# A change to a kernel

A Trainium2 kernel in raw Bass. Each change is traced through the code before it is run; then its result is given, and at the end why.

## The inputs

From the reference program:

~~~python
D_MODEL = 1024
BATCH = 1
SEQ = 512
DEPTH = 2
DEC_BATCH = 8
DEC_SEQ = 4
PAST_LEN = 4096
PAGE_SIZE = 128
N_MIXERS = 2
N_RET_LAYERS = (DEPTH + 1) // 2
N_DN_LAYERS = DEPTH // 2
RET_HEADS = 4
RET_DK = D_MODEL // RET_HEADS
RET_DV = 2 * RET_DK
RET_QW = RET_HEADS * RET_DK
RET_VW = RET_HEADS * RET_DV
RET_IN = 2 * RET_QW + 2 * RET_VW
RET_CHUNK = 128
DN_QK_HEADS = 8
DN_V_HEADS = 16
DN_DK = 128
DN_DV = 128
DN_QW = DN_QK_HEADS * DN_DK
DN_VW = DN_V_HEADS * DN_DV
DN_CONV_CH = 2 * DN_QW + DN_VW
DN_IN = DN_CONV_CH + DN_VW + 2 * DN_V_HEADS
DN_CONV_W = 4
DN_CHUNK = 64
N_EXPERTS = 16
N_GROUPS = 4
EXPERTS_PER_GROUP = N_EXPERTS // N_GROUPS
TOP_K = 2
GROUP_SCORE_K = 2
D_EXPERT = D_MODEL // 4
N_MOD = 6
ALPHA = (2.0 * DEPTH) ** 0.25
BETA_INIT = (8.0 * DEPTH) ** -0.25
LN_EPS = 1e-5
F32 = jnp.float32
kernel_name = "hybrid_retention_gdn_groupmoe_step"
~~~

The reference program's inputs, by name, type and shape:

~~~text
x_prompt: float32 [1, 512, 1024]
x_sample: float32 [8, 4, 1024]
state_ret: float32 [1, 8, 4, 256, 512]
state_dn: float32 [1, 8, 16, 128, 128]
state_conv: float32 [1, 8, 3, 4096]
c_prompt: float32 [1, 1024]
c_sample: float32 [8, 1024]
w_ada: float32 [2, 1024, 6144]
b_ada: float32 [2, 6144]
ln_g: float32 [2, 2, 1024]
ln_b: float32 [2, 2, 1024]
ret_w_in: float32 [1, 1024, 6144]
ret_gn_g: float32 [1, 512]
ret_w_out: float32 [1, 2048, 1024]
dn_w_in: float32 [1, 1024, 6176]
dn_conv_w: float32 [1, 4, 4096]
dn_a_log: float32 [1, 16]
dn_dt_bias: float32 [1, 16]
dn_norm_g: float32 [1, 128]
dn_w_out: float32 [1, 2048, 1024]
router_w: float32 [1024, 16]
router_b: float32 [16]
moe_w_gu: float32 [2, 16, 1024, 512]
moe_w_down: float32 [2, 16, 256, 1024]
~~~

## The kernel

This version passes the check below. Parts that the changes do not touch are left out, as marked.

~~~python
from contextlib import ExitStack
import numpy as np
import concourse.bass as bass
from concourse import mybir
F32 = mybir.dt.float32
I32 = mybir.dt.int32
U32 = mybir.dt.uint32
ALU = mybir.AluOpType
ACT = mybir.ActivationFunctionType
AX = mybir.AxisListType
P = 128
D = 1024
KD = D // P
SEQ, DECB, DECL = 512, 8, 4
NPT = SEQ // P
NS = DECB * DECL
NTOK = SEQ + NS
NT = NPT + 1
NMOD = 6
MODW = NMOD * D
W = 512
HEADS = 4
DK, DV = 256, 512
NE = 16
DE = 256
RING = 3
# ... lines 27 to 29 left out
MAXT = (2 * NTOK) // P + NE
# ... lines 31 to 35 left out
class Chain:
    def __init__(self, eng, sem):
        self.eng, self.sem, self.n = eng, sem, 0
    def mark(self, ins):
        self.n += 1
        ins.then_inc(self.sem, 1)
        return self.n
    def __call__(self, ins):
        self.mark(ins)
        self.eng.wait_ge(self.sem, self.n)
class Core:
# ... lines 47 to 53 stand in the diff
        self.ring = self.sb(ctx, "ring", [P, RING, KD, W])
        self.ps = [ctx.enter_context(nc.psum_tensor(f"bank{i}", [P, W], F32)) for i in range(8)]
# ... lines 56 to 83 stand in the diff
    def __enter__(self):
        return self
    def sem(self, name):
        s = self.core.nc.alloc_semaphore(f"{self.name}_{name}")
        self.sems.append(s)
        return s
    def pool_sem(self, name):
        return self.core.nc.alloc_semaphore(f"{self.name}_{name}")
    def sb(self, name, shape, dt=F32):
        return self.core.sb(self.ctx, f"{self.name}_{name}", shape, dt)
    def __exit__(self, *exc):
        if exc[0] is None:
# ... lines 96 to 103 left out
            self.ctx.close()
        return False
def setup_and_modulation(core):
    nc, d = core.nc, core.dram
# ... lines 108 to 205 stand in the diff
    sp.dma_start(to[0:NS, 1, :], d["mod"][1:1 + DECB, cols].unsqueeze(1).broadcast_to([DECB, DECL, D])
                 ).then_inc(sem, 16)
def sample_parts(pe, core, bank, w):
    for k in range(KD):
        j = k % 4
        last = pe.matmul(bank[NS * j:NS * (j + 1), :], core.hT[:, k, SEQ:NTOK], core.ring[:, w % RING, k, :],
                         start=(k < 4), stop=(k >= 4), skip_group_check=True)
# ... lines 213 to 216 left out
        last = pe.transpose(core.ps[banks[k // 4]][:, (k % 4) * n:(k % 4 + 1) * n],
                            src[0:n, k * P:(k + 1) * P], core.ident[0:n, 0:n])
    return last
def keep_turned(act, core, t, banks, done, dst=None):
    n = rows(t)
    for half in range(2):
        to = core.hT[:, 4 * half:4 * half + 4, tok(t)] if dst is None else dst[:, 4 * half:4 * half + 4, 0:n]
        act.activation(to, core.ps[banks[half]][:, 0:4 * n].rearrange("p (k n) -> p k n", k=4),
                       ACT.Copy).then_inc(done, 1)
def first_features(core):
    nc, d = core.nc, core.dram
    with Stage(core, "in") as st:
        x = st.sb("x", [P, NT, D])
        shift, scale = st.sb("shift", [P, 2, D]), st.sb("scale", [P, 2, D])
        x_in, vec_in, steps, h_done, turned, kept = (st.sem(n) for n in (
# ... lines 232 to 261 left out
def retention(core):
    nc, d = core.nc, core.dram
    ps = core.ps
    H = HEADS
    UNITS = 3 * NT
    with Stage(core, "ret") as st:
# ... lines 268 to 289 left out
        parts = st.sb("parts", [P, W])
# ... lines 291 to 297 left out
        def taken(u):
            h, r = u // UNITS, u % UNITS
            if r < 2 * NT:
                return s["vg_taken"], 2 * NT * h + r + 1
            return s["qk_taken"], NT * h + r - 2 * NT + 1
# ... lines 303 to 317 left out
        with nc.Block() as block:
            @block.sync
            def _(sp):
                for to, name in ((cos, "c_cos"), (sin, "c_sin"), (dec, "c_dec"), (qdec, "c_qdec"), (kdec, "c_kdec"),
                                 (sdec, "c_sdec"), (seqmask, "c_seqmask")):
                    sp.dma_start(to[:], d[name]).then_inc(s["consts"], 16)
                sp.dma_start(dec_s[:], d["c_dec_s"]).then_inc(s["consts"], 16)
                sp.dma_start(kdec_s[:], d["c_kdec_s"]).then_inc(s["consts"], 16)
                sp.dma_start(gn[:], d["ret_gn_g"].broadcast_to([P, DV])).then_inc(s["consts"], 16)
                sp.wait_ge(s["zeroed"], 1)
                for i in range(MINT, MAXT):
                    sp.dma_start(d["y_rows"][P * i:P * (i + 1), :], og[:].rearrange("p a n -> p (a n)")
                                 ).then_inc(s["zeros_out"], 16)
                for i in range(MAXT):
# ... lines 332 to 339 stand in the diff
                        sp.wait_ge(s[f"ss_out{n % 2}"], 16 * (n // 2))
                    sp.dma_start(Ss[:, n % 2], d["state_ret"][0, b, h].rearrange("(a p) v -> p a v", p=P)
                                 ).then_inc(s[f"ss_in{n % 2}"], 16)
                def step(what, h, i):
# ... lines 344 to 350 left out
                    if what == "seq":
# ... lines 352 to 355 left out
                                     ).then_inc(s[f"ss_out{n % 2}"], 16)
# ... lines 357 to 363 stand in the diff
            @block.tensor
            def _(pe):
# ... lines 366 to 372 stand in the diff
                        pe.wait_ge(s["parts_kept"], 3 * h + b + 1)
                        pe.matmul(ps[u % 2][0:NS, :], core.fold[:, :], parts[:, :], start=True, stop=True).then_inc(proj, 1)
# ... lines 375 to 381 stand in the diff
                        last = pe.matmul(ps[u % 2][:, :], core.hT[:, k, tok(t)], core.ring[:, w % RING, k, :],
                                         start=(k == 0), stop=(k == KD - 1))
                    last.then_inc(proj, 1)
                def step(what, h, i):
# ... lines 386 to 470 left out
            def _(act):
                act.wait_ge(s["padded"], 2)
                def project(h, b, t, u):
                    if t == NPT - 1:
                        act.wait_ge(s["parts_done"], 3 * h + b + 1)
                        if u > NT:
                            act.wait_ge(proj, u - NPT + 1)
                        if b == 2 and h > 0:
                            act.wait_ge(s["o_ps"], NT * h)
                        act.activation(parts[:, :], ps[(u + 1) % 2][:, :], ACT.Copy).then_inc(s["parts_kept"], 1)
                    if b == 2:
                        return
                    n = rows(t)
                    act.wait_ge(proj, u + 1)
                    if t == 0 and h >= 2:
                        act.wait_ge(s["gated"], NT * (h - 1))
                        act.wait_ge(s["ss_done"], 2 * DECB * (h - 1))
                    dst = (v, gate)[b]
                    act.activation(dst[0:n, h % 2, t, :], ps[u % 2][0:n, :], (ACT.Copy, ACT.Silu)[b]
                                   ).then_inc(s["vg_taken"], 1)
                def step(what, h, i):
# ... lines 492 to 512 left out
            def _(pool):
# ... lines 514 to 519 left out
                def project(h, b, t, u):
                    if b == 1:
                        pool.wait_ge(*taken(u))
                        n = rows(t)
                        pool.tensor_tensor(gate[0:n, h % 2, t, :], gate[0:n, h % 2, t, :], gn[0:n, :],
                                           ALU.mult).then_inc(s["gate_done"], 1)
                def step(what, h, i):
# ... lines 527 to 547 left out
                program(project, step)
            @block.vector
            def _(dve):
# ... lines 551 to 556 stand in the diff
                    x = NT * h + t
                    dve.wait_ge(proj, u + 1)
                    src = ps[u % 2][0:n, :].rearrange("p (g f) -> p g f", f=P)
                    bc = lambda tab: tab[0:n, t, :].unsqueeze(1).broadcast_to([n, 4, P])
                    if h > 0:
                        dve.wait_ge(s["qkT_turned"], x - NT + 1)
                        if t < NPT:
                            dve.wait_ge(s["kd_done"], NPT * (h - 1) + t + 1)
                        else:
                            dve.wait_ge(s["kds_done"], DECB * h)
                    chain.mark(dve.tensor_tensor(turned[0:n], src, bc(cos), ALU.mult))
                    A = turned[0:n].rearrange("p (s e) f -> p s e f", e=2)
                    X = src.rearrange("p (s e) f -> p s e f", e=2)
                    out = qk[0:n, t, :].rearrange("p (s e f) -> p s e f", e=2, f=P)
                    sines = sin[0:n, t, :].unsqueeze(1).broadcast_to([n, 2, P])
                    chain.mark(dve.tensor_tensor(out[:, :, 1, :], X[:, :, 0, :], sines, ALU.mult))
                    dve.tensor_tensor(out[:, :, 0, :], X[:, :, 1, :], sines, ALU.mult).then_inc(s["qk_taken"], 1)
                    dve.wait_ge(*taken(u))
                    dve.wait_ge(s["dsteps"], chain.n)
                    chain.mark(dve.tensor_tensor(out[:, :, 0, :], A[:, :, 0, :], out[:, :, 0, :], ALU.subtract))
                    dve.tensor_tensor(out[:, :, 1, :], A[:, :, 1, :], out[:, :, 1, :], ALU.add).then_inc(s["rot"], 1)
                    dve.wait_ge(s["rot"], x + 1)
                    dve.wait_ge(s["dsteps"], chain.n)
                def step(what, h, i):
# ... lines 581 to 636 left out
                    if what == "norm":
# ... lines 638 to 642 left out
                        if x == 0:
                            dve.wait_ge(s["zeros_out"], 16 * (2 * MAXT - MINT))
# ... lines 645 to 655 left out
        self.g, self.G, self.beta = f("g", NT, 16), f("G", NT, 16), f("beta", NT, 16)
# ... lines 657 to 660 left out
def delta_gates(core, t, masks):
    nc, d, ps = core.nc, core.dram, core.ps
    with Stage(core, "gates") as st:
        wab, ab = st.sb("wab", [P, KD, 32]), st.sb("ab", [P, NT, 32])
# ... lines 665 to 670 stand in the diff
        s = {n: st.sem(n) for n in ("ins", "conv_in", "zeroed", "ab_done", "ab_kept", "x_done", "absd", "exped", "lned", "aled",
                                    "beta_done", "steps", "g_done", "sums_done", "dif_done", "out_done", "rows_done",
                                    "rows_kept", "rows_out", "smp_ps", "smp_kept", "conv_ps", "conv_kept")}
        with nc.Block() as block:
            @block.sync
            def _(sp):
                sp.dma_start(wab[:], d["dn_w_in"][0, :, 6144:6176].rearrange("(k p) n -> p k n", p=P)).then_inc(s["ins"], 16)
# ... lines 678 to 683 stand in the diff
                sp.dma_start(rows28[4:28, :], d["state_conv"][0].rearrange("b r c -> (b r) c")).then_inc(s["conv_in"], 16)
                sp.wait_ge(s["rows_kept"], 2)
                sp.dma_start(d["G_rows"][0:NPT].rearrange("t h n -> h t n"),
# ... lines 687 to 693 stand in the diff
                for i in range(NT):
# ... lines 695 to 707 left out
                                     start=True, stop=True)
# ... lines 709 to 718 stand in the diff
                last.then_inc(s["rows_done"], 1)
# ... lines 720 to 729 left out
            def _(act):
                act.wait_ge(s["ab_done"], 1)
                act.wait_ge(s["zeroed"], 1)
                act.activation(ab[:, 0:NPT, :], ps[0][:, 0:NPT * 32].rearrange("p (t n) -> p t n", n=32), ACT.Copy
                               ).then_inc(s["ab_kept"], 1)
                act.activation(ab[0:NS, NPT, :], ps[0][0:NS, NPT * 32:NT * 32], ACT.Copy).then_inc(s["ab_kept"], 1)
# ... lines 736 to 739 left out
                act.wait_ge(s["ins"], total)
                act.activation(al[:], al[:], ACT.Exp).then_inc(s["aled"], 1)
                act.wait_ge(s["exped"], 1)
                act.activation(e[:], e[:], ACT.Ln, bias=1.0).then_inc(s["lned"], 1)
                act.activation(t.beta[:], ab[:, :, 16:32], ACT.Sigmoid).then_inc(s["beta_done"], 1)
                act.wait_ge(s["conv_ps"], 1)
                for i in range(2):
                    act.activation(t.conv[:, 16 * i:16 * i + 16, :], ps[4 + i][:, 0:448].rearrange("p (c n) -> p c n", n=28),
                                   ACT.Copy).then_inc(s["conv_kept"], 1)
# ... lines 749 to 786 left out
def delta(core, t, masks):
    nc, d, ps = core.nc, core.dram, core.ps
    G = HEADS
    UN = 21
    HALF = NTOK // 2
    PRE = 3 + SEQ + DECB * 7
    NC = NPT
    with Stage(core, "dn") as st:
# ... lines 795 to 802 left out
        T, TT, X = (st.sb(n, [P, 8, NS]) for n in ("T", "TT", "X"))
# ... lines 804 to 871 left out
        def taken(U):
            g, b, c, half = unit(U)
# ... lines 874 to 879 stand in the diff
        def follow(project, step, later=None, late=LATE):
            for item in schedule():
                if item[0] == "mm":
                    if item[2] == KD - 1:
                        project(item[1])
                    if later and item[2] == late and item[1] > 0:
                        later(item[1] - 1)
                else:
                    step(item[0], item[1], item[2] if len(item) > 2 else None)
        with nc.Block() as block:
            @block.sync
            def _(sp):
                sp.dma_start(ng[:], d["dn_norm_g"].broadcast_to([P, P])).then_inc(s["ins"], 16)
                for h in range(4):
                    src = d["G_rows"][NPT].rearrange("(g h) n -> h g n", h=4)[h, :, 0:NS]
                    sp.dma_start(GBs[quad(h)], src.unsqueeze(0).broadcast_to([NS, G, NS])).then_inc(s["gbs_in"], 16)
# ... lines 896 to 902 left out
                def decay_in(x):
                    g, i = x // NC, x % NC
                    sp.dma_start(GB[:, x % 2], d["G_rows"][i:i + 1, 4 * g:4 * g + 4, :].broadcast_to([P, 4, P])
                                 ).then_inc(s[f"gb_in{x % 2}"], 16)
# ... lines 907 to 913 stand in the diff
                        sp.wait_ge(s["d_done"], x + 1)
# ... lines 915 to 931 left out
                        sp.dma_start(oTd[:, 4 * x:4 * x + 4, ROW], oTs[:]).then_inc(s["oTs_out"], 16)
# ... lines 933 to 942 stand in the diff
                sp.wait_ge(s["oTs_out"], 16 * G)
                sp.wait_ge(s["S_out"], 16 * G)
                for j in range(8):
                    sp.wait_ge(s["cv_kept"], j + 1)
                    cols = slice(W * j, W * (j + 1))
                    sp.dma_start(d["conv_p"][0, 0, :, cols], cv[j % 2][0:3, :]).then_inc(s[f"cv_out{j % 2}"], 16)
# ... lines 949 to 953 left out
            def _(pe):
# ... lines 955 to 965 stand in the diff
                                for h in range(4):
                                    mm = pe.matmul(ps[U % 2][quad(h), 0:P], core.hT[:, kk, ROW],
                                                   core.ring[:, w % RING, kk, h * P:(h + 1) * P],
# ... lines 969 to 1196 left out
                def project(U):
                    g, b, c, half = unit(U)
                    act.wait_ge(core.proj_done[1], U + 1)
                    if b == 2:
                        if c < NC:
                            if g:
                                act.wait_ge(s["og_done"], 4 * (NC * (g - 1) + c + 1))
                            act.activation(z[:, c, :], ps[U % 2][:, :], ACT.Silu).then_inc(s["z_taken"], 1)
                        else:
                            if g:
                                act.wait_ge(s["osg_done"], g)
                            act.activation(zs[:, :], ps[U % 2][:, 0:P], ACT.Silu).then_inc(s["z_taken"], 1)
                        return
                    F, r = fc(g, b, c), fc(g, b, c) % 2
                    seqs = pre[:, r, 3 + SEQ:PRE].rearrange("p (b w) -> p b w", w=7)
                    if half == 0:
                        if F >= 2:
                            act.wait_ge(s["conv_done"], F - 1)
                            act.wait_ge(s["cst_done"], F - 1)
                        act.activation(seqs[:, :, 0:3], t.conv[:, channel(g, b, c), 4:28].rearrange("p (b w) -> p b w", w=3),
                                       ACT.Copy).then_inc(s["pre_parts"], 1)
                        act.activation(pre[:, r, 3:3 + HALF], ps[U % 2][:, 0:HALF], ACT.Copy).then_inc(s["pre_parts"], 1)
                        return
                    act.activation(pre[:, r, 3 + HALF:3 + SEQ], ps[U % 2][:, 0:SEQ - HALF], ACT.Copy).then_inc(s["pre_parts"], 1)
                    act.activation(seqs[:, :, 3:7], ps[U % 2][:, SEQ - HALF:HALF].rearrange("p (b w) -> p b w", w=DECL),
                                   ACT.Copy).then_inc(s["pre_parts"], 1)
# ... lines 1223 to 1347 left out
                def project(U):
                    g, b, c, half = unit(U)
                    if b == 2:
                        pool.wait_ge(s["z_taken"], NT * g + c + 1)
                        if c < NC:
                            zz = z[:, c, :].rearrange("p (h f) -> p h f", h=4)
                            pool.tensor_tensor(zz, zz, ng[:, :].unsqueeze(1).broadcast_to([P, 4, P]), ALU.mult
                                               ).then_inc(s["zg_done"], 1)
                        else:
                            pool.tensor_tensor(zs[:, :], zs[:, :], ng[:, :], ALU.mult).then_inc(s["zg_done"], 1)
                    elif half == 1:
                        F, ch = fc(g, b, c), channel(g, b, c)
                        pool.wait_ge(s["conv_done"], F + 1)
                        pool.tensor_copy(t.conv[:, ch, 0:3], pre[:, F % 2, SEQ:SEQ + 3])
                        pool.tensor_copy(t.conv[:, ch, 3:27].rearrange("p (b w) -> p b w", w=3),
                                         pre[:, F % 2, 3 + SEQ:PRE].rearrange("p (b w) -> p b w", w=7)[:, :, 4:7]
                                         ).then_inc(s["cst_done"], 1)
# ... lines 1365 to 1419 left out
            def _(dve):
# ... lines 1421 to 1526 left out
                def solve_step(what, p, l):
# ... lines 1528 to 1555 left out
                    if what == "P" and l == 4:
# ... lines 1557 to 1559 left out
                        for q in range(4):
                            ins = dve.tensor_tensor(TTf[quad(q), b, :, quad(q)], TT[quad(q)], f8(6, quad(q)), ALU.subtract)
# ... lines 1562 to 1642 left out
                def step(what, x, l):
# ... lines 1644 to 1657 stand in the diff
        t16, both, dest, w = f("t16", NT, NE), f("both", NT, NE), f("dest", NT, NE), f("w", 2, NT)
        cmp5, nt, start, t256 = f("cmp5", NE, NT), f("nt", NE), f("start", NE), f("t256", NE, NE)
        end, exp_t, exp_f = f("end", NE), f("exp_t", MAXT, NE), f("exp_f", MAXT + 1)
# ... lines 1661 to 1691 stand in the diff
                dve.tensor_tensor(e[:], logits[:], bc(mx[:], NE), ALU.subtract).then_inc(shifted, 1)
# ... lines 1693 to 1720 left out
                dve.tensor_tensor(both[:], both[:], bc(rowmask[:], NE), ALU.mult).then_inc(both_done, 1)
# ... lines 1722 to 1743 left out
                chain(dve.tensor_scalar(exp_f[:, 0:MAXT], exp_f[:, 0:MAXT], float(NE - 1), None, ALU.min))
                chain(dve.tensor_scalar(exp_t[:, 0:MAXT // 2, 0:1], tiles[:].rearrange("p (a b) -> p a b", b=2)[:, :, 0:1],
                                        end[:, NE - 1:NE], None, ALU.is_lt))
# ... lines 1747 to 1752 stand in the diff
                for t in range(NT):
# ... lines 1754 to 1758 left out
def experts(core, l, plan):
    nc, d, ps = core.nc, core.dram, core.ps
# ... lines 1761 to 1764 left out
    with Stage(core, f"exp{l}") as st:
# ... lines 1766 to 1770 left out
        s = {n: st.sem(n) for n in names}
# ... lines 1772 to 1776 left out
        def tiles(eng, step, first=0):
# ... lines 1778 to 1784 left out
        with nc.Block() as block:
            @block.sync
            def _(sp):
                def step(i, v, p, early):
# ... lines 1789 to 1856 left out
            def _(act):
# ... lines 1858 to 1863 left out
                def step(i, v, p, early):
# ... lines 1865 to 1885 left out
            def _(dve):
                def step(i, v, p, early):
# ... lines 1888 to 1899 left out
            def _(pool):
                pool.sem_inc(s["y_free"], 2)
                last = pool.value_load(plan.experts[0:1, MAXT:MAXT + 1], min_val=1, max_val=MAXT // 2 - 1)
                with pool.Fori(0, last + 1) as p:
                    for v in range(2):
                        pool.wait_ge(s["y_kept_act"], p * 2 + (v + 2))
                        pool.wait_ge(s["y_kept_dve"], p * 2 + (v + 2))
                        pool.dma_start(yr[:, bass.ds(p * 2 + v, 1), :], y[:, v, :]).then_inc(s[f"y_out{v}"], 16)
                        pool.wait_ge(s[f"y_out{v}"], p * 16 + 16)
                        pool.sem_inc(s["y_free"], 1)
def combine(core, l, plan, x_from, x_to, more):
    nc, d, ps = core.nc, core.dram, core.ps
    SLOTS = 3 if more else NT
    with Stage(core, f"comb{l}") as st:
# ... lines 1914 to 1916 left out
        s = {n: st.sem(n) for n in ("steps", "y_used", "weighed", "turned", "kept")}
        for t in range(NT):
            s[f"got{t}"] = st.pool_sem(f"outputs_got{t}")
        with nc.Block() as block:
            @block.sync
            def _(sp):
                r.gates(sp)
                r.load(sp, x_from)
# ... lines 1925 to 1931 stand in the diff
            @block.gpsimd
# ... lines 1933 to 1998 left out
class Residual:
    def __init__(self, core, st, l, half, more):
        self.core, self.l, self.half, self.more = core, l, half, more
# ... lines 2002 to 2017 left out
        for to, name in ((self.g, "ln_g"), (self.b, "ln_b")):
# ... lines 2019 to 2025 left out
    def load(self, sp, source):
        for t in range(NT):
            sp.dma_start(self.x[0:rows(t), t, :], source(t)).then_inc(self.x_in[t], 16)
# ... lines 2029 to 2049 left out
    def fold_vectors(self, dve, chain, spare):
        dve.wait_ge(self.vec_in, self.vec_total)
        for m, n in ((0, P), (1, NS)):
            scale, shift, fold = self.scale[0:n, m, :], self.shift[0:n, m, :], spare[0:n, :]
# ... lines 2054 to 2056 left out
    def join(self, dve, chain, t, pieces, y_taken):
# ... lines 2058 to 2064 left out
        for cols, y, scratch in pieces:
            ins = dve.scalar_tensor_tensor(scratch, self.gate[0:n, m, cols], 1.0, y, ALU.add, ALU.mult)
            if y_taken is None:
                chain(ins)
            else:
                ins.then_inc(y_taken[0], 1)
# ... lines 2071 to 2089 left out
def mixer_end(core, l, oT, x_from, x_to, hk, logits):
    nc, d, ps = core.nc, core.dram, core.ps
    with Stage(core, f"end{l}") as st:
        extra = st.sb("extra", [P, KD, W])
        scratch = st.sb("scratch", [P, 2, W])
        parts = st.sb("parts", [P, 2, W])
        rw = st.sb("rw", [P, KD, NE])
# ... lines 2097 to 2103 stand in the diff
            def _(sp):
# ... lines 2105 to 2113 left out
            def _(pe):
                for j in range(3):
                    pe.wait_ge(*core.arrival(base + j))
# ... lines 2117 to 2158 left out
            def _(dve):
                chain = Chain(dve, s["steps"])
                chain(dve.memset(logits[:], 0.0))
                taken = [s["y_taken"], 0]
# ... lines 2163 to 2192 left out
def constants():
# ... lines 2194 to 2212 left out
    ds = s[None, :] - s[:, None]
    same = (s[None, :] // DECL == s[:, None] // DECL)
# ... lines 2215 to 2227 left out
    c["c_before"] = np.tile((e[None, :] < e[:, None])[None], (P, 1, 1)).astype(f)
    c["c_tiles"] = np.tile(np.arange(MAXT, dtype=f), (P, 1))
    c["c_rowmask"] = np.ones((P, NT), f)
    c["c_rowmask"][NS:, NPT] = 0
    c["c_own"] = own.astype(f)
    c["c_incl"] = (i[:, None] <= i[None, :]).astype(f)
# ... lines 2234 to 2239 stand in the diff
    c["c_own4"] = np.tile(own.astype(f), (4, 1))
# ... lines 2241 to 2244 left out
_NAMES = ["x_prompt", "x_sample", "state_ret", "state_dn", "state_conv", "c_prompt", "c_sample", "w_ada", "b_ada",
          "ln_g", "ln_b", "ret_w_in", "ret_gn_g", "ret_w_out", "dn_w_in", "dn_conv_w", "dn_a_log", "dn_dt_bias",
          "dn_norm_g", "dn_w_out", "router_w", "router_b", "moe_w_gu", "moe_w_down"]
# ... lines 2248 to 2254 stand in the diff
        x = nc.dram_tensor(name + "_rows", [NTOK, D], F32).ap()
        d[name] = lambda t, x=x: x[tok(t), :]
    d["rows"] = nc.dram_tensor("expert_rows", [MAXT * P, D], F32).ap()
# ... lines 2258 to 2274 left out
    with ExitStack() as ctx:
        core = Core(nc, ctx, d)
        core.out_block = lambda l, j: wo[l][:, 8 * (j // 2):8 * (j // 2) + 8, W * (j % 2):W * (j % 2) + W]
# ... lines 2278 to 2283 left out
        with ExitStack() as mid:
            tables = Gates(core, mid)
            masks = {"incl": core.sb(mid, "incl", [P, P]), "incl_s": core.sb(mid, "incl_s", [NS, NS]),
                     "same": core.sb(mid, "same", [NS, NS]), "levels": core.sb(mid, "levels", [P, 5, NS]),
# ... lines 2288 to 2321 left out
def kernel(**inputs):
# ... lines 2323 to 2330 left out
    for name, value in given.items():
        a = _np.ascontiguousarray(value)
        arrays[f"in_{name}_dram"] = a
        args.append(nc.dram_tensor(f"in_{name}_dram", a.shape, _mybir.dt.from_np(a.dtype), kind="ExternalInput").ap())
    outs = []
    for i, (shape, dtype) in enumerate(_OUTS):
        dt = _mybir.dt.from_np(_np.dtype(dtype))
        outs.append(nc.dram_tensor(f"out_{i}_dram", shape, dt, kind="ExternalOutput").ap())
# ... lines 2339 to 2341 left out
~~~

## The check

Each version is built for the chip and then run in the instruction-level simulator with its race detector on. The run must end, and the outputs must be finite and agree with the reference within bounds. A version can fail by a data race, a semaphore race, a deadlock, NaN or inf, wrong values, a read of memory that it has not written, or a refusal by the build. The simulator fills memory that was never written with NaN and refuses most reads of bytes that still belong to an earlier tile.

## Change 1, to the kernel above

~~~diff
--- before.py
+++ after.py
@@ -47,7 +47,6 @@
     def __init__(self, nc, ctx, dram):
         self.nc, self.ctx, self.dram = nc, ctx, dram
         self.ident = self.sb(ctx, "ident", [P, P])
-        self.ones = self.sb(ctx, "ones", [P, P])
         self.fold = self.sb(ctx, "fold", [P, NS])
         self.eps = self.sb(ctx, "eps", [P, 4])
         self.hT = self.sb(ctx, "hT", [P, KD, NTOK])
@@ -56,28 +55,69 @@
         self.landed = [ctx.enter_context(nc.semaphore(f"weights_landed{s}")) for s in range(RING)]
         self.ada_done = ctx.enter_context(nc.semaphore("ada_done"))
         self.proj_done = [ctx.enter_context(nc.semaphore(f"proj_done{l}")) for l in range(2)]
-        self.blocks = [((self.ada_done, w + 1), 1) for w in range(2 * MODW // W)]
-        self.base = [None, None]
+        self.ada_bias, self.ada_kept, self.ada_out = (ctx.enter_context(nc.semaphore(n)) for n in ("ada_bias", "ada_kept", "ada_out"))
+        self.cT = self.sb(ctx, "cT", [P, KD, NS])
+        self.res = self.sb(ctx, "res", [P, P])
+        self.blocks, self.ada_w, self.mix, self.ada_at = [], [], [[], []], [{}, {}]
+        self.loaded = 0
+        def modulation(n):
+            l, cols = n // (MODW // W), slice(W * (n % (MODW // W)), W * (n % (MODW // W)) + W)
+            src = dram["w_ada"][l].rearrange("(k p) n -> p k n", p=P)[:, :, cols]
+            self.ada_w.append(len(self.blocks))
+            self.blocks.append(((self.ada_done, n + 1), [(slice(0, KD), slice(0, W), src)]))
+        for n in range(4):
+            modulation(n)
         for l in range(2):
-            self.base[l] = len(self.blocks)
             for j, pieces in enumerate(dram["mixer_blocks"][l]):
                 n = NT * (j + 1) if l == 0 else 21 * (j // 3) + (8, 16, 21)[j % 3]
+                self.mix[l].append(len(self.blocks))
                 self.blocks.append(((self.proj_done[l], n) if j < 12 else None, pieces))
-        self.next = [b for b in self.base]
+                if 2 - l <= j < 10 - l:
+                    self.ada_at[l][j] = len(self.ada_w)
+                    modulation(len(self.ada_w))
+            if l == 0:
+                for n in range(4):
+                    modulation(len(self.ada_w))
     def sb(self, ctx, name, shape, dt=F32):
         return ctx.enter_context(self.nc.sbuf_tensor(name, shape, dt))
     def arrival(self, w):
-        n = sum(x if isinstance(x, int) else len(x) for _, x in self.blocks[w % RING:w + 1:RING])
+        n = sum(len(pieces) for _, pieces in self.blocks[w % RING:w + 1:RING])
         return self.landed[w % RING], 16 * n
-    def mixer_weights(self, sp, l, count=1):
-        for _ in range(count):
-            w = self.next[l]
-            free = self.blocks[w - RING][0]
+    def load(self, sp, last):
+        while self.loaded <= last:
+            w = self.loaded
+            free = self.blocks[w - RING][0] if w >= RING else None
             if free:
                 sp.wait_ge(*free)
             for chunks, cols, src in self.blocks[w][1]:
                 sp.dma_start(self.ring[:, w % RING, chunks, cols], src).then_inc(self.landed[w % RING], 16)
-            self.next[l] += 1
+            self.loaded += 1
+    def bias_in(self, sp, n, to=None):
+        l, col = n // (MODW // W), W * (n % (MODW // W))
+        if to is None:
+            sp.wait_ge(self.ada_out, 16 * n)
+            to = self.res[:]
+        src = self.dram["b_ada"][l, col:col + W].rearrange("(j o c) -> j o c", j=4, o=1).broadcast_to([4, NS, P])
+        sp.dma_start(to, src).then_inc(self.ada_bias, 16)
+    def modulation_out(self, sp, n, src=None):
+        l, col = n // (MODW // W), W * (n % (MODW // W))
+        sp.wait_ge(self.ada_kept, n + 1)
+        src = self.res[:] if src is None else src
+        to = self.dram["mod"][:, l * MODW + col:l * MODW + col + W].rearrange("r (j c) -> j r c", j=4)
+        sp.dma_start(to, src).then_inc(self.ada_out, 16)
+    def modulate(self, pe, n, bank):
+        w = self.ada_w[n]
+        pe.wait_ge(*self.arrival(w))
+        for k in range(KD):
+            for j in range(4):
+                last = pe.matmul(bank[NS * j:NS * (j + 1), 0:P], self.cT[:, k, :], self.ring[:, w % RING, k, P * j:P * (j + 1)],
+                                 start=(k == 0), stop=(k == KD - 1), skip_group_check=True)
+        last.then_inc(self.ada_done, 1)
+    def keep_modulation(self, dve, n, bank, to=None, last=None):
+        to = self.res[:] if to is None else to
+        dve.wait_ge(self.ada_done, n + 1)
+        dve.wait_ge(self.ada_bias, 16 * ((n if last is None else last) + 1))
+        dve.tensor_tensor(to, bank[:, 0:P], to, ALU.add).then_inc(self.ada_kept, 1)
 class Stage:
     def __init__(self, core, name):
         self.core, self.name, self.sems, self.ctx = core, name, [], ExitStack()
@@ -108,98 +148,52 @@
     with Stage(core, "ada") as st:
         NC = 1 + DECB
         c_rows = st.sb("c_rows", [NC, D])
-        cT = st.sb("cT", [P, KD, 32])
-        parts = st.sb("parts", [P, RING, W])
-        fold = st.sb("fold", [P, NC])
-        mod = st.sb("mod", [NC, 2 * MODW])
-        consts_in, c_in, bias_in = st.sem("consts_in"), st.sem("c_in"), st.sem("bias_in")
+        cT = core.cT
+        res = st.sb("res", [P, 4, P])
+        consts_in, c_in = st.sem("consts_in"), st.sem("c_in")
         zeroed, c_silu, c_turned, cT_ready = st.sem("zeroed"), st.sem("c_silu"), st.sem("c_turned"), st.sem("cT_ready")
-        parts_kept, folded, block_kept = st.sem("parts_kept"), st.sem("folded"), st.sem("block_kept")
-        mod_out = st.sem("mod_out")
-        NB = 2 * MODW // W
-        w_ada = [d["w_ada"][l].rearrange("(k p) n -> p k n", p=P) for l in range(2)]
         with nc.Block() as block:
             @block.sync
             def _(sp):
+                sp.dma_start(c_rows[0:1, :], d["c_prompt"]).then_inc(c_in, 16)
+                sp.dma_start(c_rows[1:NC, :], d["c_sample"]).then_inc(c_in, 16)
                 sp.dma_start(core.ident[:, :], d["c_ident"]).then_inc(consts_in, 16)
-                sp.dma_start(fold[:, :], d["c_fold"]).then_inc(consts_in, 16)
+                core.load(sp, RING - 1)
                 sp.dma_start(core.eps[:, :], d["c_eps"]).then_inc(consts_in, 16)
                 sp.dma_start(core.fold[:, :], d["c_fold4"]).then_inc(consts_in, 16)
-                sp.dma_start(c_rows[0:1, :], d["c_prompt"]).then_inc(c_in, 16)
-                sp.dma_start(c_rows[1:NC, :], d["c_sample"]).then_inc(c_in, 16)
-                for l in range(2):
-                    sp.dma_start(mod[:, l * MODW:(l + 1) * MODW],
-                                 d["b_ada"][l:l + 1, :].broadcast_to([NC, MODW])).then_inc(bias_in, 16)
-                for s in range(RING):
-                    sp.dma_start(core.ring[:, s], w_ada[0][:, :, s * W:(s + 1) * W]).then_inc(core.landed[s], 16)
-                per = MODW // W // RING
-                for l in range(2):
-                    with sp.Fori(1 - l, per) as i:
-                        for s in range(RING):
-                            sp.wait_ge(core.ada_done, i * RING + (l * per * RING + s - RING + 1))
-                            sp.dma_start(core.ring[:, s], w_ada[l][:, :, bass.ds((i * RING + s) * W, W)]
-                                         ).then_inc(core.landed[s], 16)
-                core.mixer_weights(sp, 0, RING)
-                for l in range(2):
-                    sp.wait_ge(block_kept, NB // 2 * (l + 1) + RING)
-                    sp.dma_start(d["mod"][:, l * MODW:(l + 1) * MODW],
-                                 mod[:, l * MODW:(l + 1) * MODW]).then_inc(mod_out, 16)
-                sp.wait_ge(mod_out, 32)
-                sp.wait_ge(consts_in, 64)
+                for n in range(4):
+                    core.bias_in(sp, n, res[:, n, :])
+                core.load(sp, core.mix[0][2])
+                for n in range(4):
+                    core.modulation_out(sp, n, res[:, n, :])
+                sp.wait_ge(core.ada_out, 16 * 4)
+                sp.wait_ge(consts_in, 48)
             @block.gpsimd
             def _(pool):
-                pool.memset(core.ones[:, :], 1.0).then_inc(zeroed, 1)
                 pool.memset(cT[:, :, :], 0.0).then_inc(zeroed, 1)
             @block.scalar
             def _(act):
                 act.wait_ge(c_in, 32)
                 act.activation(c_rows[:, :], c_rows[:, :], ACT.Silu).then_inc(c_silu, 1)
-                act.wait_ge(zeroed, 2)
+                act.wait_ge(zeroed, 1)
                 act.wait_ge(c_turned, 1)
                 act.activation(cT[:, :, 0:NC], core.ps[7][:, 0:KD * NC].rearrange("p (k m) -> p k m", k=KD),
                                ACT.Copy).then_inc(cT_ready, 1)
-                with act.Fori(0, NB // RING) as i:
-                    for s in range(RING):
-                        act.wait_ge(core.ada_done, i * RING + (s + 1))
-                        act.activation(parts[:, s, :], core.ps[s][:, :], ACT.Copy).then_inc(parts_kept, 1)
             @block.tensor
             def _(pe):
-                pe.wait_ge(consts_in, 64)
+                pe.wait_ge(consts_in, 48)
                 pe.wait_ge(c_silu, 1)
                 for k in range(KD):
                     last = pe.transpose(core.ps[7][:, k * NC:(k + 1) * NC], c_rows[:, k * P:(k + 1) * P],
                                         core.ident[0:NC, 0:NC])
                 last.then_inc(c_turned, 1)
                 pe.wait_ge(cT_ready, 1)
-                def products(i, s):
-                    pe.wait_ge(core.landed[s], i * 16 + 16)
-                    for k in range(KD):
-                        j = k % 4
-                        last = pe.matmul(core.ps[s][32 * j:32 * j + 32, :], cT[:, k, :], core.ring[:, s, k, :],
-                                         start=(k < 4), stop=(k >= 4), skip_group_check=True)
-                    last.then_inc(core.ada_done, 1)
-                def fold_up(i, s):
-                    pe.wait_ge(parts_kept, i * RING + (s + 1))
-                    pe.wait_ge(block_kept, i * RING + RING)
-                    pe.matmul(core.ps[RING + s][0:NC, :], fold[:, :], parts[:, s, :],
-                              start=True, stop=True).then_inc(folded, 1)
-                with pe.Fori(0, NB // RING) as i:
-                    products(i, 0)
-                    products(i, 1)
-                    fold_up(i, 0)
-                    products(i, 2)
-                    fold_up(i, 1)
-                    fold_up(i, 2)
+                for n in range(4):
+                    core.modulate(pe, n, core.ps[n])
             @block.vector
             def _(dve):
-                dve.sem_inc(block_kept, RING)
-                dve.wait_ge(bias_in, 32)
-                with dve.Fori(0, NB // RING) as i:
-                    for s in range(RING):
-                        dve.wait_ge(folded, i * RING + (s + 1))
-                        cols = bass.ds((i * RING + s) * W, W)
-                        dve.tensor_tensor(mod[:, cols], core.ps[RING + s][0:NC, :], mod[:, cols],
-                                          ALU.add).then_inc(block_kept, 1)
+                for n in range(4):
+                    core.keep_modulation(dve, n, core.ps[n], res[:, n, :], 3)
 def vectors_in(sp, d, l, part, to, sem):
     cols = slice(l * MODW + part * D, l * MODW + (part + 1) * D)
     sp.dma_start(to[:, 0, :], d["mod"][0:1, cols].broadcast_to([P, D])).then_inc(sem, 16)
@@ -332,8 +326,13 @@
                     sp.dma_start(d["rows"][P * i:P * (i + 1), :], og[:].rearrange("p a n -> p (a n)")
                                  ).then_inc(s["zeros_out"], 16)
                 def project(h, b, t, u):
-                    if t == 0 and (h, b) != (0, 0):
-                        core.mixer_weights(sp, 0)
+                    j = 3 * h + b
+                    if t == 0 and j:
+                        core.load(sp, core.mix[0][j] + RING - 1)
+                    if j in core.ada_at[0] and t == 0:
+                        core.bias_in(sp, core.ada_at[0][j])
+                    if j in core.ada_at[0] and t == NPT:
+                        core.modulation_out(sp, core.ada_at[0][j])
                 def state_in(h, b):
                     n = DECB * h + b
                     if n >= 2:
@@ -357,7 +356,8 @@
                         if n + 2 < DECB * H:
                             state_in((n + 2) // DECB, (n + 2) % DECB)
                 program(project, step)
-                core.mixer_weights(sp, 0)
+                core.load(sp, core.mix[0][14])
+                sp.wait_ge(core.ada_out, 16 * 12)
                 sp.wait_ge(s["s_out"], 16 * H)
                 for k in range(2):
                     sp.wait_ge(s[f"ss_out{k}"], 16 * H * DECB // 2)
@@ -366,7 +366,8 @@
                 pe.wait_ge(s["consts"], 160)
                 pe.wait_ge(s["padded"], 2)
                 def project(h, b, t, u):
-                    w = core.base[0] + 3 * h + b
+                    w = core.mix[0][3 * h + b]
+                    n = core.ada_at[0].get(3 * h + b)
                     if t == 0:
                         pe.wait_ge(*core.arrival(w))
                     if t == NPT:
@@ -375,7 +376,12 @@
                         return
                     if u >= 2:
                         pe.wait_ge(*taken(u - 2))
+                    if n is not None and t == NPT - 1:
+                        pe.wait_ge(core.ada_kept, n + 1)
                     for k in range(KD):
+                        if n is not None and t == NPT - 2 and k == KD // 2:
+                            pe.wait_ge(*taken(u - 1))
+                            core.modulate(pe, n, ps[(u + 1) % 2])
                         if t == NPT - 1 and k == KD // 2:
                             pe.wait_ge(*taken(u - 1))
                             sample_parts(pe, core, ps[(u + 1) % 2], w).then_inc(s["parts_done"], 1)
@@ -551,6 +557,8 @@
                 chain = Chain(dve, s["dsteps"])
                 dve.wait_ge(s["consts"], 160)
                 def project(h, b, t, u):
+                    if t == NPT - 2 and 3 * h + b in core.ada_at[0]:
+                        core.keep_modulation(dve, core.ada_at[0][3 * h + b], ps[(u + 1) % 2])
                     if b != 2:
                         return
                     n = rows(t)
@@ -665,6 +673,7 @@
         dt, al, rowmask = st.sb("dt", [P, 16]), st.sb("al", [P, 16]), st.sb("rowmask", [P, NT])
         x, e = st.sb("x", [P, NT, 16]), st.sb("e", [P, NT, 16])
         gseq = st.sb("gseq", [NS, DECB, 16])
+        ones = st.sb("ones", [P, P])
         gT = st.sb("gT", [16, NTOK])
         tri, tri_s, same = masks["incl"], masks["incl_s"], masks["same"]
         rows28 = st.sb("rows28", [28, 4096])
@@ -678,6 +687,7 @@
                 sp.dma_start(dt[:], d["dn_dt_bias"].broadcast_to([P, 16])).then_inc(s["ins"], 16)
                 sp.dma_start(al[:], d["dn_a_log"].broadcast_to([P, 16])).then_inc(s["ins"], 16)
                 sp.dma_start(rowmask[:], d["c_rowmask"]).then_inc(s["ins"], 16)
+                sp.dma_start(ones[:], d["c_ones"]).then_inc(s["ins"], 16)
                 for name, to in masks.items():
                     sp.dma_start(to[:], d["c_" + name]).then_inc(s["ins"], 16)
                 sp.dma_start(rows28[0:4, :], d["dn_conv_w"][0]).then_inc(s["conv_in"], 16)
@@ -687,7 +697,7 @@
                              gT[:, 0:SEQ].rearrange("h (t n) -> h t n", n=P)).then_inc(s["rows_out"], 16)
                 sp.dma_start(d["G_rows"][NPT, :, 0:NS], gT[:, SEQ:NTOK]).then_inc(s["rows_out"], 16)
                 sp.wait_ge(s["rows_out"], 32)
-            total = 16 * (4 + len(masks))
+            total = 16 * (5 + len(masks))
             @block.tensor
             def _(pe):
                 pe.wait_ge(s["ins"], total)
@@ -709,10 +719,10 @@
                 last.then_inc(s["sums_done"], 1)
                 for i in range(NT):
                     n = rows(i)
-                    last = pe.matmul(ps[2][0:n, i * 16:(i + 1) * 16], core.ones[:, :] if i < NPT else same[:, :], t.g[0:n, i, :],
+                    last = pe.matmul(ps[2][0:n, i * 16:(i + 1) * 16], ones[:, :] if i < NPT else same[:, :], t.g[0:n, i, :],
                                      start=True, stop=True)
                 last.then_inc(s["sums_done"], 1)
-                pe.matmul(ps[3][:, 0:P], core.ones[0:NS, :], gseq[:].rearrange("p b h -> p (b h)"),
+                pe.matmul(ps[3][:, 0:P], ones[0:NS, :], gseq[:].rearrange("p b h -> p (b h)"),
                           start=True, stop=True).then_inc(s["sums_done"], 1)
                 for i in range(NPT):
                     last = pe.matmul(ps[6][0:16, i * P:(i + 1) * P], t.g[:, i, :], tri[:, :], start=True, stop=True)
@@ -874,6 +884,7 @@
             if b == 2:
                 return s["z_taken"], NT * g + c + 1
             return s["pre_parts"], 4 * fc(g, b, c) + 2 + 2 * half
+        ada = {UN * (j // 3) + (0, 8, 16)[j % 3] + 3: n for j, n in core.ada_at[1].items()}
         LATE = 3
         ROW = slice(SEQ, NTOK)
         quad = lambda q: slice(NS * q, NS * (q + 1))
@@ -907,7 +918,7 @@
                 decay_in(0)
                 decay_in(1)
                 state_in(0)
-                first = {UN * g + u: j for g in range(G) for j, u in enumerate((0, 8, 16))}
+                first = {UN * g + u: 3 * g + j for g in range(G) for j, u in enumerate((0, 8, 16))}
                 def step(what, x, h):
                     g, i = x // NC, x % NC
                     if what == "AD" and x + 2 < NC * G:
@@ -933,10 +944,15 @@
                 for item in schedule():
                     if item[0] == "mm":
                         if item[2] == 0 and item[1] in first and item[1] > 0:
-                            core.mixer_weights(sp, 1)
+                            core.load(sp, core.mix[1][first[item[1]]] + RING - 1)
+                        if item[2] == 0 and item[1] + 3 in ada:
+                            core.bias_in(sp, ada[item[1] + 3])
+                        if item[2] == 0 and item[1] - 1 in ada:
+                            core.modulation_out(sp, ada[item[1] - 1])
                     else:
                         step(item[0], item[1], item[2] if len(item) > 2 else None)
-                core.mixer_weights(sp, 1)
+                core.load(sp, core.mix[1][14])
+                sp.wait_ge(core.ada_out, 16 * 24)
                 for k in range(2):
                     sp.wait_ge(s[f"ss_out{k}"], 16 * 8)
                 sp.wait_ge(s["oT_out"], 16 * NC * G)
@@ -955,11 +971,16 @@
                 ident = core.ident
                 def product(U, k):
                     g, b, c, half = unit(U)
-                    w = core.base[1] + 3 * g + b
+                    w = core.mix[1][3 * g + b]
                     if k == 0:
                         pe.wait_ge(*core.arrival(w))
                         if U >= 2:
                             pe.wait_ge(*taken(U - 2))
+                        if U - 1 in ada:
+                            pe.wait_ge(core.ada_kept, ada[U - 1] + 1)
+                    if U in ada and k == KD // 2:
+                        pe.wait_ge(*taken(U - 1))
+                        core.modulate(pe, ada[U], ps[(U + 1) % 2])
                     if b == 2 and c == NPT:
                         if k == KD - 1:
                             for kk in range(KD):
@@ -1644,14 +1665,17 @@
                     chunk_step(what, x)
                     solve_step(what, x, l)
                     sample_step(what, x, l)
-                follow(lambda U: None, step, convolve)
+                def project(U):
+                    if U in ada:
+                        core.keep_modulation(dve, ada[U], ps[(U + 1) % 2])
+                follow(project, step, convolve)
 def routing(core, l, hk, logits, plan):
     nc, d, ps = core.nc, core.dram, core.ps
     with Stage(core, f"route{l}") as st:
         f = lambda name, *shape: st.sb(name, [P, *shape])
-        strict, bias, cw4, cw16, thr, before, tiles, rowmask = (
+        strict, bias, cw4, cw16, thr, before, tiles, rowmask, ones = (
             f("strict", P), f("bias", NE), f("cw4", 4), f("cw16", NE), f("thr", NT), f("before", NE, NE),
-            f("tiles", MAXT), f("rowmask", NT))
+            f("tiles", MAXT), f("rowmask", NT), f("ones", P))
         mx, e, probs, sel = f("mx", NT), f("e", NT, NE), f("probs", NT, NE), f("sel", NT, NE)
         pairs, gs, geq = f("pairs", NT * 4, 6), f("gs", NT, 4), f("geq", NT, 4)
         one = [f("one0", NT, NE), f("one1", NT, NE)]
@@ -1661,31 +1685,46 @@
         consts, steps, shifted, exped, both_done, rank_done, placed = (
             st.sem(n) for n in ("consts", "steps", "shifted", "exped", "both_done", "rank_done", "placed"))
         sent = st.pool_sem("rows_sent")
+        late = range(12, 16)
+        res = st.sb("res", [P, 4, P]) if l == 0 else None
         with nc.Block() as block:
             @block.sync
             def _(sp):
                 for to, name in ((strict, "c_strict"), (cw4, "c_cw4"), (cw16, "c_cw16"), (thr, "c_thr"),
-                                 (before, "c_before"), (tiles, "c_tiles"), (rowmask, "c_rowmask")):
+                                 (before, "c_before"), (tiles, "c_tiles"), (rowmask, "c_rowmask"), (ones, "c_ones")):
                     sp.dma_start(to[:], d[name]).then_inc(consts, 16)
                 sp.dma_start(bias[:], d["router_b"].rearrange("(o e) -> o e", o=1).broadcast_to([P, NE])
                              ).then_inc(consts, 16)
+                if l == 0:
+                    core.load(sp, core.ada_w[late[0]] + RING - 1)
+                    for n in late:
+                        core.bias_in(sp, n, res[:, n - late[0], :])
+                    core.load(sp, core.ada_w[late[-1]])
+                    for n in late:
+                        core.modulation_out(sp, n, res[:, n - late[0], :])
+                    sp.wait_ge(core.ada_out, 16 * (late[-1] + 1))
             @block.scalar
             def _(act):
                 act.wait_ge(shifted, 1)
                 act.activation(e[:], e[:], ACT.Exp).then_inc(exped, 1)
             @block.tensor
             def _(pe):
+                if l == 0:
+                    for n in late[:3]:
+                        core.modulate(pe, n, ps[n - late[0] + 1])
                 pe.wait_ge(both_done, 1)
                 for t in range(NT + 1):
                     out = ps[0][:, t * NE:(t + 1) * NE]
                     for u in range(min(t + 1, NT)):
-                        last = pe.matmul(out, strict[:, :] if u == t else core.ones[:, :], both[:, u, :],
+                        last = pe.matmul(out, strict[:, :] if u == t else ones[:, :], both[:, u, :],
                                          start=(u == 0), stop=(u == min(t, NT - 1)))
                 last.then_inc(rank_done, 1)
+                if l == 0:
+                    core.modulate(pe, late[3], ps[4])
             @block.vector
             def _(dve):
                 chain = Chain(dve, steps)
-                dve.wait_ge(consts, 16 * 8)
+                dve.wait_ge(consts, 16 * 9)
                 bc = lambda a, n: a.unsqueeze(2).broadcast_to([P, a.shape[1], n])
                 row = lambda a, n: a.unsqueeze(1).broadcast_to([P, n, a.shape[1]])
                 chain(dve.tensor_reduce(mx[:], logits[:], AX.X, ALU.max))
@@ -1747,6 +1786,9 @@
                 chain(dve.tensor_reduce(exp_f[:, MAXT:MAXT + 1], exp_t[:, 1:MAXT // 2, 0:1].rearrange("p a b -> p (a b)"),
                                         AX.X, ALU.add))
                 chain(dve.tensor_copy(plan.experts[:], exp_f[0:1, :]))
+                if l == 0:
+                    for n in late:
+                        core.keep_modulation(dve, n, ps[n - late[0] + 1], res[:, n - late[0], :], late[-1])
             @block.gpsimd
             def _(pool):
                 pool.wait_ge(placed, 1)
@@ -1925,7 +1967,7 @@
                 r.vectors(sp)
                 if more:
                     sp.wait_ge(s[f"got{NT - 1}"], 32)
-                    core.mixer_weights(sp, l + 1, RING)
+                    core.load(sp, core.mix[l + 1][0] + RING - 1)
                 for t in range(NT):
                     r.store(sp, t, x_to)
                 r.stored(sp)
@@ -2097,7 +2139,7 @@
         r = Residual(core, st, l, 0, True)
         names = ("parts_done", "parts_kept", "extra_in", "rw_in", "y_done", "y_taken", "steps", "turned", "kept", "logits_done", "logits_kept")
         s = {n: st.sem(n) for n in names}
-        base = core.base[l] + 12
+        base = core.mix[l][12]
         blocks = [core.ring[:, (base + j) % RING] for j in range(3)] + [extra[:]]
         with nc.Block() as block:
             @block.sync
@@ -2234,6 +2276,7 @@
     c["c_incl_s"] = ((s[:, None] <= s[None, :]) & same).astype(f)
     c["c_same"] = same.astype(f)
     r = np.arange(NS)
+    c["c_ones"] = np.ones((P, P), f)
     c["c_ident4"] = np.tile(np.eye(NS, dtype=f), (4, 1))
     c["c_incl4"] = np.tile(c["c_incl_s"], (4, 1))
     c["c_lower4"] = np.tile(((r[None, :] < r[:, None]) & same).astype(f), (4, 1))
@@ -2248,7 +2291,7 @@
 def build(nc, names, args, outs):
     d = dict(zip(names, args))
     (d["y_p"], d["y_s"], d["ret_p"], d["ret_s"], d["dn_p"], d["dn_s"], d["conv_p"], d["conv_s"]) = outs
-    d["mod"] = nc.dram_tensor("mod_rows", [1 + DECB, 2 * MODW], F32).ap()
+    d["mod"] = nc.dram_tensor("mod_rows", [NS, 2 * MODW], F32).ap()
     d["oT"] = nc.dram_tensor("oT_spill", [P, 16, NTOK], F32).ap()
     d["G_rows"] = nc.dram_tensor("G_rows", [NT, 16, P], F32).ap()
     for name in ("x1", "x2", "x3"):
~~~

### Trace

1. The diff, in order.
- Core: `core.ones` goes. `cT` [P,8,32], `res` [P,P] and semaphores `ada_bias`, `ada_kept`, `ada_out` come. One block list now mixes modulation and mixer blocks. New: `load`, `bias_in`, `modulation_out`, `modulate`, `keep_modulation`.
- Setup: only modulation blocks 0 to 3, banks 0 to 3, stage buffer `res` [P,4,P].
- Retention and delta: one modulation block beside each of eight weight blocks, in bank 0 or 1.
- Gates and routing: a local `ones` from `c_ones`. Routing 0 does blocks 12 to 15 in banks 1 to 4.
- Combine, mixer_end: new block indices. `mod_rows` grows to 32 rows.

2. Block numbering.
- Modulations 0..3 take indices 0..3. Mixer 0 has j=0,1,2 at 4,5,6.
- Then ada4=7, j3=8, ada5=9, j4=10, and so on to j9=20, ada11=21, j10=22, j11=23, j12..14=24,25,26.
- ada12..15 are 27..30.
- Mixer 1 has j0=31, j1=32, ada16=33, j2=34, ada17=35, up to j8=46, ada23=47, j9..14=48..53.
- Modulations total 4+8+4+8=24, which is 2*6144/512. The old loads of a mixer (3+11+1) agree with 15 blocks.

3. Setup ring. `core.load(sp, RING - 1)` fills 0,1,2. `load(sp, 6)` waits `ada_done` 1,2,3,4 for indices 3,4,5,6. PE waits for index 3 at `landed[0]`≥32, two one-piece blocks. The bias DMAs sit before these waits and depend on nothing. `ada_bias` reaches 64, and every keep waits 16*4. `consts_in` gets three DMAs, 48, as both waits say. This closes.

4. Is `cT` complete before its first read? Pool zeroes it and ACT waits `zeroed` 1 before writing columns 0:9. PE waits `cT_ready`, so the zeroing is ordered too. Columns 9..31 are zeros, giving bias-only rows 9..31 of `mod_rows`, finite and unread by the printed `1:1 + DECB`.

5. Are the shapes and layout right? Bank partition 32j+r holds row r of columns 128j..128j+127. `bias_in` sends [4,32,128] to [128,128], with column piece j on partitions 32j. `modulation_out` rearranges `"r (j c) -> j r c"`, the same order. A [32,D] destination fed from [8,4,D] already stands in `vectors_in`. Each output quadrant sees `start` only at its own k=0. The Trainium skill's PSUM page puts the zero region at bank × quadrant, so four interleaved groups in different quadrants are independent.

6. Retention ring, by hand.
- j=1: index 7 waits `proj_done0`≥5.
- j=2: index 8 waits ≥10.
- j=3: index 9 waits ≥15; 10 waits `ada_done`≥5, from j=2 t=2.
- j=9: index 22 waits `ada_done`≥11.
- j=10: 23 waits ≥50; 24 waits `ada_done`≥12.
- j=11: 25. Tail: 26, after `proj_done0`≥60.
PE needs index 9 at j=3 t=2, and sp issues it at j=3 t=0 after only j=2 work. No cycle appears.

7. Banks in retention: does the modulation overwrite an unread bank? At t=2, k=4, PE waits `taken(u - 1)` and writes `ps[(u+1)%2]`, the bank of unit u-1. Unit u accumulates in the other bank. At t=3 `pe.wait_ge(core.ada_kept, n + 1)` precedes the overwrite. The later sample parts use unit t=2's bank after `taken`. For b=2, DVE keeps the modulation before unit t=2's rotation, and PE's modulate waits only for t=1's rotation, already behind DVE. Closed both ways.

8. `res` reuse. At j=2, `bias_in(4)` waits `ada_out`≥64, and the keep waits `ada_bias`≥80. The output waits `ada_kept`≥5. At j=3, `bias_in(5)` waits `ada_out`≥80. Only one DMA of each kind is in flight, so no partial count can stand in. The DMA page's warning about shared semaphores does not bite. The stage ends at `ada_out`≥192.

9. Does each reader find its part of `mod`? First features read l=0 shift and scale, columns 0..2047, blocks 0..3. Blocks 4..11 are out by the end of retention, before mixer_end 0. The next layer's shift and scale, blocks 12..15, are out by the end of routing 0, before combine. Blocks 16..23 are out by the end of delta at `ada_out`≥384.

10. Routing 0. Index 27 follows blocks with `None`, so it takes no wait. Slot 0's reader was mixer_end, an earlier stage. 28 and 29 follow, then 30 waits `ada_done`≥13. PE does 12,13,14 without any DVE dependence, then the ranks, then 15 in `ps[4]`. DVE keeps all four last, at `ada_bias`≥256. Four distinct banks need no reuse wait. `consts` is eight plus bias, 16*9. `ones` reaches PE through DVE's wait and `both_done`. Combine loads 31,32,33 at `ada_done` 14,15,16, all met.

11. Delta map: `ada` holds U=11,19,24,32,40,45,53,61 for blocks 16..23. Bias goes at U=8,16,21,29,37,42,50,58; output at 12,20,25,33,41,46,54,62. Each output precedes the next bias (20 before 21, 41 before 42). Loads: U=8 gives 34 after `proj_done1`≥8. U=16 gives 35 after ≥16 and 36 after `ada_done`≥17, from U=11. U=63 gives 49 after `proj_done1`≥63 and 50 after `ada_done`≥24, from U=61. The tail gives 53. Each modulation block is issued before its U.

12. Delta banks. At U=11, k=4, PE waits `taken(10)` and writes `ps[0]`. Unit 12 waits `ada_kept`≥17 at k=0. U=19 and its follower U=20 (the sample unit, gated at k=0 too) behave alike. None of the `ada` units is itself a sample unit (20,41,62,83).

13. Can the earlier `taken(U - 1)` deadlock? It moves a PE wait from (U+1, k=0) to (U, k=4). For U=11, ACT's take of unit 10 wants `conv_done` of a feature convolved around U=8, earlier on DVE. For U=40 it wants `og_done` of group 0, chunk 2. The schedule is left out, so the position of that chunk's PE steps is not visible. ACT itself blocks there in order, so a PE step between those two points that needs no ACT could close a cycle. DVE's keep at U, k=7 needs PE's k=4 and its bias load.

14. Gates: `ins` has five named DMAs plus masks, as `total` says. `c_ones` is added to `constants()`. Persistent SBUF grows by 1024+512-512=1024 bytes per partition. Delta's total cannot be formed from the printed lines. The new vector operands are one PSUM and one SBUF input, legal for the engine.

15. Weighing. No printed line gives a race, a missing wait or a wrong column. The riskiest new access is the modulation written into the shared projection bank mid-unit. It is closed by `pe.wait_ge(*taken(u - 1))` before it and the `ada_kept` wait after it. What remains is the kilobyte in delta and the unseen schedule. The forecast is a pass.

Verdict before the run: it passes the check (chance of passing: 82 in 100).

### Result

The version passed the check. It also gave the right result on a Trainium2 chip.

## Why change 1 passed

A near version failed with a semaphore race:

~~~text
SemaphoreRace: DVE (I-242) waits for semaphore $106 ada_bias >= 16, which can be met by SP (I-60) (incremented it to 16) and also by SP (I-63) (incremented it to 64): on hardware the wait may pass after either.
~~~

From that version to this one:

~~~diff
--- before.py
+++ after.py
@@ -114,8 +114,8 @@
                                  start=(k == 0), stop=(k == KD - 1), skip_group_check=True)
         last.then_inc(self.ada_done, 1)
-    def keep_modulation(self, dve, n, bank, to=None):
+    def keep_modulation(self, dve, n, bank, to=None, last=None):
         to = self.res[:] if to is None else to
         dve.wait_ge(self.ada_done, n + 1)
-        dve.wait_ge(self.ada_bias, 16 * (n + 1))
+        dve.wait_ge(self.ada_bias, 16 * ((n if last is None else last) + 1))
         dve.tensor_tensor(to, bank[:, 0:P], to, ALU.add).then_inc(self.ada_kept, 1)
 class Stage:
@@ -194,5 +194,5 @@
             def _(dve):
                 for n in range(4):
-                    core.keep_modulation(dve, n, core.ps[n], res[:, n, :])
+                    core.keep_modulation(dve, n, core.ps[n], res[:, n, :], 3)
 def vectors_in(sp, d, l, part, to, sem):
     cols = slice(l * MODW + part * D, l * MODW + (part + 1) * D)
@@ -1789,5 +1789,5 @@
                 if l == 0:
                     for n in late:
-                        core.keep_modulation(dve, n, ps[n - late[0] + 1], res[:, n - late[0], :])
+                        core.keep_modulation(dve, n, ps[n - late[0] + 1], res[:, n - late[0], :], late[-1])
             @block.gpsimd
             def _(pool):
~~~

The easiest place to break is `ada_bias` where several bias loads are in flight. Setup issues four `bias_in` DMAs with no wait between them, all incrementing one semaphore. Routing 0 does the same for blocks 12 to 15.

The near version waited `16 * (n + 1)`, so 16 for block 0. The message says this can be met by I-60 (to 16) and by I-63 (to 64). I-60 and I-63 are likely the first and fourth bias loads. The DMA page of the Trainium skill gives the rule: a DMA's increments come from up to 16 engines that finish independently. With two in flight on one semaphore, a later DMA's increments can fill an earlier DMA's count. DVE could then add to a slice of `res` whose bias had not fully landed.

Here `(n if last is None else last) + 1` makes every setup keep wait 64 and every routing keep 256, the full total each time. In retention and delta `last` stays `None`. That is sound because `bias_in` first waits `ada_out >= 16 * n`. That output waited `ada_kept >= n`, and that keep had waited for the previous bias, so one bias load is in flight.

The shared projection bank is held by `pe.wait_ge(*taken(u - 1))` before the modulation and the `ada_kept` wait after it.

The trace in hindsight. The forecast was right. Steps 3, 8 and 10 decide the semaphore question: keeps wait `16*4` in setup, 80 for block 4 with one bias load in flight, and `ada_bias`≥256 in routing. They give the right counts, but step 3 never says that four loads are in flight or why 16 would be unsafe for block 0. Step 15 names the projection bank as riskiest; steps 7 and 12 close that. Step 13 rested on the left-out schedule, and step 14 on a delta space total that cannot be formed. The result settles both doubts for the build and the simulator, and the chip run also ended with the right result.

To carry over. When a change puts several DMAs in flight on one semaphore, check that each increment a wait does not count is ordered after that wait or after the increments it counts. Without that order, a count meant for the first DMA alone does not show that it has landed.
